# MLP down projection of groups 0 to 2: columns regrouped into a 512-wide prompt product and a shared sample product, with a matching three-part accumulation into the residual

A Trainium2 kernel in raw Bass, reviewed for correctness before it was run.

## The reference

~~~python
import math
import jax, jax.numpy as jnp
from jax import lax
import numpy as np
D_MODEL = 1024
BATCH = 1
SEQ = 512
DEPTH = 2
DEC_BATCH = 8
DEC_SEQ = 8
PAST_LEN = 4096
PAGE_SIZE = 128
CONV_WIDTH = 512
CONV_K = 3
RET_HEADS = 4
RET_DK = 128
RET_DV = 256
RET_QK_WIDTH = RET_HEADS * RET_DK
RET_V_WIDTH = RET_HEADS * RET_DV
RET_CHUNK = 128
MEM_LEN = 256
MEM_HEADS = 4
MEM_HEAD_DIM = 128
MEM_WIDTH = MEM_HEADS * MEM_HEAD_DIM
N_BRANCH = 3
D_FF = 4 * D_MODEL
ROPE_BASE = 10000.0
LN_EPS = 1e-5
GN_EPS = 1e-6
DEEPNORM_ALPHA = (2 * DEPTH) ** 0.25
DEEPNORM_BETA = (8 * DEPTH) ** -0.25
SPLITS = (CONV_WIDTH, CONV_WIDTH, CONV_WIDTH, RET_QK_WIDTH, RET_QK_WIDTH,
          RET_V_WIDTH, RET_V_WIDTH, MEM_WIDTH, N_BRANCH * D_MODEL)
IN_WIDTH = sum(SPLITS)
kernel_name = "hybrid_conv_retention_memory_deepnorm_step"
def layer_norm(x, g, b):
    xf = x.astype(jnp.float32)
    mu = xf.mean(-1, keepdims=True)
    var = jnp.square(xf - mu).mean(-1, keepdims=True)
    y = (xf - mu) * lax.rsqrt(var + LN_EPS) * g.astype(jnp.float32) + b.astype(jnp.float32)
    return y.astype(x.dtype)
def rotary(x, pos):
    half = x.shape[-1] // 2
    inv = ROPE_BASE ** (-jnp.arange(half, dtype=jnp.float32) / half)
    ang = pos.astype(jnp.float32)[:, None] * inv[None, :]
    cos = jnp.cos(ang)[None, :, None, :]
    sin = jnp.sin(ang)[None, :, None, :]
    xf = x.astype(jnp.float32)
    x1, x2 = xf[..., :half], xf[..., half:]
    return jnp.concatenate([x1 * cos - x2 * sin, x1 * sin + x2 * cos], axis=-1)
def short_conv(u, buf, w):
    t = u.shape[1]
    full = jnp.concatenate([buf.astype(u.dtype), u], axis=1)
    y = full[:, 0:t] * w[0]
    for j in range(1, CONV_K):
        y = y + full[:, j:j + t] * w[j]
    return y, full[:, -(CONV_K - 1):]
def retention(q, k, v, s0):
    b, t, h, _ = q.shape
    c = RET_CHUNK if t % RET_CHUNK == 0 else t
    n = t // c
    log_g = jnp.log1p(-jnp.exp2(-5.0 - jnp.arange(h, dtype=jnp.float32)))
    idx = jnp.arange(c, dtype=jnp.float32)
    rel = idx[:, None] - idx[None, :]
    causal = rel >= 0
    dmask = jnp.where(causal[None], jnp.exp(jnp.where(causal, rel, 0.0)[None] * log_g[:, None, None]), 0.0)
    q_decay = jnp.exp((idx + 1.0)[None, :] * log_g[:, None])
    k_decay = jnp.exp((c - 1.0 - idx)[None, :] * log_g[:, None])
    chunk_decay = jnp.exp(c * log_g)
    def to_chunks(a):
        return a.reshape(b, n, c, h, a.shape[-1]).transpose(1, 0, 3, 2, 4)
    def step(s, inp):
        qi, ki, vi = inp
        scores = jnp.einsum('bhid,bhjd->bhij', qi, ki) * dmask[None]
        o = (jnp.einsum('bhij,bhje->bhie', scores, vi)
             + jnp.einsum('bhid,bhde->bhie', qi, s) * q_decay[None, :, :, None])
        s = (s * chunk_decay[None, :, None, None]
             + jnp.einsum('bhjd,bhje->bhde', ki * k_decay[None, :, :, None], vi))
        return s, o
    s_final, o = lax.scan(step, s0, (to_chunks(q), to_chunks(k), to_chunks(v)))
    o = o.transpose(1, 0, 3, 2, 4).reshape(b, t, h, v.shape[-1])
    return o, s_final
def mem_kv(mem, w_mem_kv_l):
    b, m, _ = mem.shape
    kv = mem @ w_mem_kv_l
    k, v = jnp.split(kv, 2, axis=-1)
    return (k.reshape(b, m, MEM_HEADS, MEM_HEAD_DIM), v.reshape(b, m, MEM_HEADS, MEM_HEAD_DIM))
def mem_attention(q, mk, mv):
    s = jnp.einsum('bthd,bmhd->bhtm', q, mk).astype(jnp.float32) * (MEM_HEAD_DIM ** -0.5)
    p = jax.nn.softmax(s, axis=-1).astype(mv.dtype)
    return jnp.einsum('bhtm,bmhd->bthd', p, mv)
def trunk_layer(x, pos, conv_buf, ret_state, mk, mv, w_in, b_gate, conv_w, ret_gn_g,
                w_conv_out, w_ret_out, w_mem_out, w_out, ln1_g, ln1_b, w_up, w_down, ln2_g, ln2_b):
    b, t, _ = x.shape
    split_idx = np.cumsum(np.array(SPLITS))[:-1].tolist()
    proj = x @ w_in
    cb, cc, ch, rq, rk, rv, rg, mq, gl = jnp.split(proj, split_idx, axis=-1)
    conv_y, new_buf = short_conv(cc * ch, conv_buf, conv_w)
    a_out = (cb * conv_y) @ w_conv_out
    q = rotary(rq.reshape(b, t, RET_HEADS, RET_DK), pos)
    k = rotary(rk.reshape(b, t, RET_HEADS, RET_DK), pos) * (RET_DK ** -0.5)
    v = rv.reshape(b, t, RET_HEADS, RET_DV).astype(jnp.float32)
    o, new_state = retention(q, k, v, ret_state.astype(jnp.float32))
    mu = o.mean(-1, keepdims=True)
    var = jnp.square(o - mu).mean(-1, keepdims=True)
    o = ((o - mu) * lax.rsqrt(var + GN_EPS)).reshape(b, t, RET_V_WIDTH) * ret_gn_g.astype(jnp.float32)
    b_out = (jax.nn.silu(rg.astype(jnp.float32)) * o).astype(x.dtype) @ w_ret_out
    m_out = mem_attention(mq.reshape(b, t, MEM_HEADS, MEM_HEAD_DIM), mk, mv).reshape(b, t, MEM_WIDTH) @ w_mem_out
    g = jax.nn.sigmoid((gl + b_gate).astype(jnp.float32)).astype(x.dtype).reshape(b, t, N_BRANCH, D_MODEL)
    merged = g[:, :, 0] * a_out + g[:, :, 1] * b_out + g[:, :, 2] * m_out
    x = layer_norm(DEEPNORM_ALPHA * x + merged @ w_out, ln1_g, ln1_b)
    hdn = jnp.square(jax.nn.relu(x @ w_up))
    x = layer_norm(DEEPNORM_ALPHA * x + hdn @ w_down, ln2_g, ln2_b)
    return x, new_buf, new_state.astype(ret_state.dtype)
def setup_inputs(seed: int = 0) -> dict:
    key = jax.random.key(seed)
    ks = jax.random.split(key, 24)
    f32 = jnp.float32
    nrm = lambda k, shape, scale: jax.random.normal(k, shape, f32) * scale
    return {
        "x_prompt": nrm(ks[0], (BATCH, SEQ, D_MODEL), 1.0),
        "x_sample": nrm(ks[1], (DEC_BATCH, DEC_SEQ, D_MODEL), 1.0),
        "cache_mem_k": nrm(ks[2], (DEPTH, DEC_BATCH, MEM_LEN, MEM_HEADS, MEM_HEAD_DIM), 1.0),
        "cache_mem_v": nrm(ks[3], (DEPTH, DEC_BATCH, MEM_LEN, MEM_HEADS, MEM_HEAD_DIM), 1.0),
        "state_conv": nrm(ks[4], (DEPTH, DEC_BATCH, CONV_K - 1, CONV_WIDTH), 1.0),
        "state_ret": nrm(ks[5], (DEPTH, DEC_BATCH, RET_HEADS, RET_DK, RET_DV), RET_DK ** -0.5),
        "mem_prompt": nrm(ks[6], (BATCH, MEM_LEN, D_MODEL), 1.0),
        "w_in": nrm(ks[7], (DEPTH, D_MODEL, IN_WIDTH), D_MODEL ** -0.5),
        "b_gate": nrm(ks[8], (DEPTH, N_BRANCH * D_MODEL), 0.02),
        "conv_w": nrm(ks[9], (DEPTH, CONV_K, CONV_WIDTH), CONV_K ** -0.5),
        "ret_gn_g": 1.0 + nrm(ks[10], (DEPTH, RET_V_WIDTH), 0.02),
        "w_conv_out": nrm(ks[11], (DEPTH, CONV_WIDTH, D_MODEL), CONV_WIDTH ** -0.5),
        "w_ret_out": nrm(ks[12], (DEPTH, RET_V_WIDTH, D_MODEL), RET_V_WIDTH ** -0.5),
        "w_mem_out": nrm(ks[13], (DEPTH, MEM_WIDTH, D_MODEL), MEM_WIDTH ** -0.5),
        "w_out": nrm(ks[14], (DEPTH, D_MODEL, D_MODEL), DEEPNORM_BETA * D_MODEL ** -0.5),
        "w_mem_kv": nrm(ks[15], (DEPTH, D_MODEL, 2 * MEM_WIDTH), D_MODEL ** -0.5),
        "ln1_g": 1.0 + nrm(ks[16], (DEPTH, D_MODEL), 0.02),
        "ln1_b": nrm(ks[17], (DEPTH, D_MODEL), 0.02),
        "w_up": nrm(ks[18], (DEPTH, D_MODEL, D_FF), D_MODEL ** -0.5),
        "w_down": nrm(ks[19], (DEPTH, D_FF, D_MODEL), DEEPNORM_BETA * D_FF ** -0.5),
        "ln2_g": 1.0 + nrm(ks[20], (DEPTH, D_MODEL), 0.02),
        "ln2_b": nrm(ks[21], (DEPTH, D_MODEL), 0.02),
    }
def reference(x_prompt, x_sample, cache_mem_k, cache_mem_v, state_conv, state_ret, mem_prompt,
              w_in, b_gate, conv_w, ret_gn_g, w_conv_out, w_ret_out, w_mem_out, w_out, w_mem_kv,
              ln1_g, ln1_b, w_up, w_down, ln2_g, ln2_b):
    pos_p = jnp.arange(x_prompt.shape[1], dtype=jnp.int32)
    pos_s = PAST_LEN + jnp.arange(x_sample.shape[1], dtype=jnp.int32)
    bp = x_prompt.shape[0]
    xp, xs = x_prompt, x_sample
    mk_list, mv_list, cp_list, rp_list, cs_list, rs_list = [], [], [], [], [], []
    for l in range(DEPTH):
        lw = (w_in[l], b_gate[l], conv_w[l], ret_gn_g[l], w_conv_out[l], w_ret_out[l], w_mem_out[l],
              w_out[l], ln1_g[l], ln1_b[l], w_up[l], w_down[l], ln2_g[l], ln2_b[l])
        mk_p, mv_p = mem_kv(mem_prompt, w_mem_kv[l])
        conv0 = jnp.zeros((bp, CONV_K - 1, CONV_WIDTH), xp.dtype)
        ret0 = jnp.zeros((bp, RET_HEADS, RET_DK, RET_DV), state_ret.dtype)
        xp, cbuf_p, rst_p = trunk_layer(xp, pos_p, conv0, ret0, mk_p, mv_p, *lw)
        xs, cbuf_s, rst_s = trunk_layer(xs, pos_s, state_conv[l], state_ret[l],
                                        cache_mem_k[l], cache_mem_v[l], *lw)
        mk_list.append(mk_p)
        mv_list.append(mv_p)
        cp_list.append(cbuf_p)
        rp_list.append(rst_p)
        cs_list.append(cbuf_s)
        rs_list.append(rst_s)
    return (xp, xs, jnp.stack(mk_list), jnp.stack(mv_list), jnp.stack(cp_list),
            jnp.stack(rp_list), jnp.stack(cs_list), jnp.stack(rs_list))
_drawn_inputs = setup_inputs
def setup_inputs(seed=0):
    import zlib
    import numpy as np
    out = dict(_drawn_inputs(seed))
    spreads = {}
    factors = {'b_gate': 8.0, 'ret_gn_g': 8.0}
    for name, (base, spread) in spreads.items():
        noise = np.random.default_rng([zlib.crc32(name.encode()), seed]).standard_normal(out[name].shape)
        drawn = base * np.exp(spread * noise) if base else spread * noise
        out[name] = __import__('jax').numpy.asarray(drawn.astype(out[name].dtype))
    for name, factor in factors.items():
        out[name] = (out[name] * factor).astype(out[name].dtype)
    return out
~~~

## The kernel before

This version passed the check below.

Parts that the change does not touch are left out, as marked.

~~~python
import numpy as np
import concourse.bass as bass
from concourse import mybir
F32 = mybir.dt.float32
F32R = mybir.dt.float32r
ALU = mybir.AluOpType
ACT = mybir.ActivationFunctionType
AX = mybir.AxisListType
DEPTH = 2
D = 1024
SEQ, NB, TS = 512, 8, 8
NS = NB * TS
N = NS + SEQ
HALF = N // 2
P = 128
KT = D // P
CW, H, DK, DV, ML = 512, 4, 128, 256, 256
CHUNK = 128
NCH = SEQ // CHUNK
ALPHA = (2 * DEPTH) ** 0.25
LN_EPS, GN_EPS = 1e-5, 1e-6
ATT_SCALE = P ** -0.5
RET_SCALE = DK ** -0.5
LOG_G = [float(np.log1p(-np.exp2(-5.0 - h))) for h in range(H)]
G_CHUNK = [float(np.exp(CHUNK * g)) for g in LOG_G]
G_TS = [float(np.exp(TS * g)) for g in LOG_G]
PAD = NB * (TS + 2) + SEQ + 2
C_CB, C_CC, C_CH, C_RQ, C_MQ, C_GATE = 0, 512, 1024, 1536, 4608, 5120
T_RQK, T_RV, T_RG, T_RO, T_KV, T_MQ, T_CC, T_CH, T_CB = 0, 8, 16, 24, 40, 48, 52, 56, 60
T_AM, T_WO, T_FF, TILES = 64, 96, 104, 168
STATE_RING = 6
GRP = NB // 2
GT = GRP * TS
KV_RING = 5
SHIFT_TILES = 3
RING = 4
PIECE = KT * P
K_COS = 0
K_SIN = K_COS + N
K_DMP = K_SIN + N
K_DMS = K_DMP + H * P
K_QDP = K_DMS + H * NS
K_QDS = K_QDP + H * P
K_KDP = K_QDS + H * NS
K_KDS = K_KDP + H
K_ID = K_KDS + H * GRP
K_MEAN = K_ID + P
K_ALL = K_MEAN + P
V_BG, V_GN, V_CONV, V_LG1, V_LB1, V_LG2, V_LB2 = 0, 24, 32, 44, 52, 60, 68
V_ALL = 76
SIDE = [[], [], [], []]
# ... lines 52 to 56 left out
SIDE[0] += [("sc", "s")] + [("kvs", _i) for _i in range(NB)]
SIDE[1] += [("kt", "s")] + [("kvs", _i) for _i in range(NB)]
SIDE[2] += [("o", "s"), ("ot", "s")]
for _h in range(H):
    for _b in (0, 1):
        SIDE[2 * (_h % 2) + _b] += [("qk", _h), ("pt", _h)] + [("pv", _h)] * (_b == 0)
SIDE[0] += [("pt", "s"), ("vt", "s")]
SIDE[1] += [("pv", "s")]
SIDE[3] += [("qk", "s")]
for _x in range(2):
    SIDE[0] += [("shift", _x), ("mean", _x)]
    SIDE[1] += [("shift", _x), ("mean", _x)]
    SIDE[2] += [("sq", _x)]
    SIDE[3] += [("sq", _x)]
def use(l, bank, tag):
    return l * len(SIDE[bank]) + SIDE[bank].index(tag) + 1
def layers(nc, xT, memT, kT_cache, v_cache, conv_state, ret_state, w_in, w_conv_out, w_ret_out,
           w_mem_out, w_out, w_mem_kv, w_up, w_down, vectors, table,
           yT, kT_new, v_new, conv_new, ret_prompt, ret_sample):
    at = [(nc.sbuf_base + 31) // 32 * 32]
    def place(name, shape, dt, offset=None):
        size = 4 * int(np.prod(shape[1:]))
        if offset is None:
            offset, at[0] = at[0], at[0] + (size + 31) // 32 * 32
        return nc.alloc_sbuf_tensor_at(name, shape, dt, offset=offset)
    def here():
        return at[0]
    stage = place("stage", [P, 2, KT, 2 * P], F32)
    w_hi = place("w_hi", [P, RING, PIECE], F32R)
    w_lo = place("w_lo", [P, RING, PIECE], F32R)
    x_hi = place("x_hi", [P, KT, N], F32R)
    x_lo = place("x_lo", [P, KT, N], F32R)
    a_bhi = here()
    b_hi = place("b_hi", [P, KT, N], F32R)
    a_blo = here()
    b_lo = place("b_lo", [P, KT, N], F32R)
    rot = place("rot", [P, 2, 2, N], F32, a_bhi)
    oT = place("oT", [P, KT, N], F32, a_bhi)
    sil = place("sil", [P, KT, N], F32, a_blo)
    a_r = here()
    r = place("r", [P, KT, N], F32)
    kn = place("kn", [P, H * P], F32, a_r)
    qd = place("qd", [P, H, P], F32, a_r + 2048)
    sc = place("sc", [P, H, P], F32, a_r + 4096)
    kb1 = place("kb1", [P, H * P], F32, a_r + 6144)
    S = place("S", [P, H, DV], F32, a_r + 8192)
    on = place("on", [P, H, DV], F32, a_r + 12288)
    prod = place("prod", [P, 512], F32, a_r + 16384)
    a_g = here()
    gate = place("gate", [P, 4, N], F32)
    place("gate_rest", [P, 4096 - 4 * N], F32)
    s_in_g = place("s_in_g", [P, H, DV], F32, a_g + 16 * N)
    up = place("up", [P, 2, PAD], F32, a_g)
    a_c = here()
    place("C", [P, 11776], F32)
    def c_at(name, shape, dt, first):
        return place(name, shape, dt, a_c + 4 * first)
    qT = c_at("qT", [P, H, N], F32, 0)
    kT = c_at("kT", [P, H, N], F32, 2304)
    v = c_at("v", [P, 5, H * DV], F32, 4608)
    km = c_at("km", [P, H, ML], F32, 9728)
    vm = c_at("vm", [P, 2, CW], F32, 10752)
    s_in_c = c_at("s_in_c", [P, 2, H, DV], F32, 9728)
    s_in_v = c_at("s_in_v", [P, 2, H, DV], F32, 7680)
    q_of = c_at("q_of", [P, NB, H, GT], F32, 5632)
    s_in_w = c_at("s_in_w", [P, H, DV], F32, 6656)
    mt_hi = c_at("mt_hi", [P, KT, ML], F32R, 0)
    mt_lo = c_at("mt_lo", [P, KT, ML], F32R, 2304)
    mt_raw = c_at("mt_raw", [P, KT, ML], F32, 4608)
    mq = c_at("mq", [P, H, N], F32, 0)
    cc = c_at("cc", [P, H, N], F32, 2304)
    pr = c_at("pr", [P, 2, 4, ML], F32, 4608)
    mq_of = c_at("mq_of", [P, NB, H, GT], F32, 4608)
    p_of = c_at("p_of", [P, NB, 2, H, GT], F32, 0)
    pr_s = c_at("pr_s", [P, 2, ML], F32, 5632)
    pT = c_at("pT", [P, 2, SEQ], F32, 6656)
    ov = c_at("ov", [P, 2 * P], F32, 6656)
    kv_c = c_at("kv_c", [P, 2, 1024], F32, 7680)
# ... lines 135 to 173 left out
    gp = nc.alloc_psum_tensor("gp", [P, 4, 512], F32)
    qb = nc.alloc_psum_tensor("qb", [P, 4, 512], F32)
# ... lines 176 to 235 left out
    def tile_is_done(eng, l, t):
        eng.wait_ge(tile_done, l * TILES + t + 1 + RING)
    block_cm = nc.Block()
    block = block_cm.__enter__()
    @block.sync
    def _(sp):
        def load(l, t, half, src):
            sp.wait_ge(split_done, l * TILES + t + 2)
            rows = src.shape[0] * src.shape[1] // P
            sp.dma_start(stage[:, half, 0:rows, :], src.rearrange("l (k p) c -> p (l k) c", p=P)).then_inc(stage_full[half], 16)
# ... lines 246 to 282 left out
    def _(pool):
        pool.sem_inc(split_done, RING)
        def split_four(l, first, rows=(KT, KT)):
            n = l * TILES + first
            for s in range(RING):
                pool.wait_ge(tile_done, n + s + 1)
                if s % 2 == 0:
                    pool.wait_ge(stage_full[s // 2], l * (TILES * 4) + first * 4 + 16)
                pool.sem_inc(split_begun, 1)
                nk = rows[s // 2]
                raw = stage[:, s // 2, 0:nk, (s % 2) * P:(s % 2 + 1) * P]
                hi, lo = (w[:, s, 0:nk * P].rearrange("p (k c) -> p k c", k=nk) for w in (w_hi, w_lo))
                nc.gpsimd.tensor_scalar(hi, raw, 1.0, 1.0, ALU.mult, ALU.mult).then_inc(hi_done, 1)
                pool.wait_ge(hi_done, n + s + 1)
                for k in range(0, nk, 2):
                    ins = nc.gpsimd.tensor_tensor(lo[:, k:k + 2, :], raw[:, k:k + 2, :],
                                                  hi[:, k:k + 2, :].bitcast(F32), ALU.subtract)
                ins.then_inc(split_done, 1)
        def centre(l, x):
            pool.wait_ge(rest_in, l * 6 + 3 * x + 3)
            for k in range(KT):
                nc.gpsimd.tensor_tensor(r[:, k, :], r[:, k, :], racc[:, :], ALU.subtract).then_inc(centred, 1)
        def layer(l, last):
            with pool.Fori(0, T_AM // RING - 1) as it:
                split_four(l, it * RING + RING)
            with pool.Fori(0, (T_WO - T_AM) // RING) as it:
                split_four(l, it * RING + T_AM, rows=(KT, KT // 2))
            with pool.Fori(0, (T_FF - T_WO) // RING + 1) as it:
                split_four(l, it * RING + T_WO)
            centre(l, 0)
            with pool.Fori(0, (TILES - T_FF) // RING - 1 - last) as it:
                split_four(l, it * RING + T_FF + RING)
            if not last:
                split_four(l, TILES - RING + RING)
            else:
                split_four(l, TILES - RING)
            centre(l, 1)
        split_four(0, 0)
        with pool.Fori(0, DEPTH - 1) as l:
            layer(l, False)
        layer(DEPTH - 1, True)
    @block.tensor
    def _(pe):
        mm = nc.tensor.matmul
        pe.sem_inc(tile_done, RING)
        def product(l, t, half_t, i, hi, lo, nk=KT, wait_k=None, within=None):
            pe.wait_ge(split_done, l * TILES + t + 1 + RING)
            pe.wait_ge(pair_free[i % 2], l * (TILES // 2) + half_t + 1)
            n, last = 0, None
            for k in range(nk):
                if wait_k is not None:
                    wait_k(k)
                for w, x in ((w_hi, hi), (w_hi, lo), (w_lo, hi)):
                    for half in range(2):
                        last = mm(gp[:, 2 * (i % 2) + half, 0:HALF], w[:, i % 4, k * P:(k + 1) * P],
                                  x(k, half), start=(n == 0), stop=(n == 3 * nk - 1))
                    n += 1
                if within is not None and k == nk // 2 - 1:
                    within()
            last.then_inc(tile_done, 1)
        def half_product(l, t, part):
            i = t % 2
            if part == 0:
                pe.wait_ge(split_done, l * TILES + t + 1 + RING)
                pe.wait_ge(pair_free[i], l * (TILES // 2) + t // 2 + 1)
            for k in range(part * KT // 2, (part + 1) * KT // 2):
                for n, (w, x) in enumerate(((w_hi, x_hi), (w_hi, x_lo), (w_lo, x_hi))):
                    for half in range(2):
                        last = mm(gp[:, 2 * i + half, 0:HALF], w[:, t % 4, k * P:(k + 1) * P],
                                  x[:, k, half * HALF:(half + 1) * HALF], start=(k == n == 0),
                                  stop=(k == KT - 1 and n == 2))
            if part == 1:
                last.then_inc(tile_done, 1)
        def two_products(l, t, half_t, hi, lo, wait_k):
            behind = 3
            for step in range(KT + behind):
                for i, k in enumerate((step, step - behind)):
                    if not 0 <= k < KT:
                        continue
                    if k == 0:
                        pe.wait_ge(split_done, l * TILES + t + i + 1 + RING)
                        pe.wait_ge(pair_free[i], l * (TILES // 2) + half_t + 1)
                    if i == 0:
                        wait_k(k)
                    for n, (w, x) in enumerate(((w_hi, hi), (w_hi, lo), (w_lo, hi))):
                        for half in range(2):
                            last = mm(gp[:, 2 * i + half, 0:HALF], w[:, i, k * P:(k + 1) * P], x(k, half),
                                      start=(k == n == 0), stop=(k == KT - 1 and n == 2))
                    if k == KT - 1:
                        last.then_inc(tile_done, 1)
        def tiles_of(buf, first=None):
            def get(k, half):
                if first is None:
                    return buf[:, k, half * HALF:(half + 1) * HALF]
                return buf[:, bass.ds(first + k, 1), half * HALF:(half + 1) * HALF].rearrange("p a b -> p (a b)")
            return get
        X = (tiles_of(x_hi), tiles_of(x_lo))
        B = (tiles_of(b_hi), tiles_of(b_lo))
        M = (tiles_of(m_hi), tiles_of(m_lo))
        def take(l, bank, tag):
            pe.wait_ge(side_free[bank], use(l, bank, tag))
        def f32(out, lhsT, rhs, start=True, stop=True, shared=False):
            return mm(out, lhsT, rhs, start=start, stop=stop, **({"skip_group_check": True} if shared else {}))
        def transpose(out, in_, p=P):
            return nc.tensor.transpose(out, in_, ident[0:p, 0:p])
        def flip(out, in_, p=P):
            return f32(out, in_, ident[0:p, 0:p])
        with pe.Fori(0, DEPTH) as l:
            two_products(l, T_RQK, T_RQK // 2, *X, wait_k=lambda k: pe.wait_ge(x_ready, l * 16 + k + 1))
            for i in range(2, 8):
                product(l, T_RQK + i, (T_RQK + i) // 2, i, *X)
            with pe.Fori(0, 2) as j:
                for i in (0, 2):
                    pe.wait_ge(split_done, l * TILES + j * 4 + T_RV + i + 2 + RING)
                    for t in (1, 2, 3, 4, 0):
                        first = 0 if t == 0 else NS + (t - 1) * P
                        if t == 1:
                            pe.wait_ge(pair_free[0], l * (TILES // 2) + j * 2 + (T_RV + i) // 2 + 1)
                        elif t == 0:
                            pe.wait_ge(pair_free[1], l * (TILES // 2) + j * 2 + (T_RV + i) // 2 + 1)
                        out = gp[:, 2, 0:2 * P] if t == 0 else gp[:, (t - 1) // 2, (t - 1) % 2 * 2 * P:((t - 1) % 2 + 1) * 2 * P]
                        n = 0
# ... lines 405 to 409 left out
                        if t == 4:
                            last.then_inc(values_done, 1)
                    last.then_inc(tile_done, 2)
            def swish(i, part):
                half_product(l, T_RG + i, part)
# ... lines 415 to 559 left out
            for i in range(4):
                t = T_KV + i
                pe.wait_ge(split_done, l * TILES + t + 1 + RING)
                pe.wait_ge(pair_free[i % 2], l * (TILES // 2) + t // 2 + 1)
                n = 0
                for k in range(KT):
                    for w, x in ((w_hi, mt_hi), (w_hi, mt_lo), (w_lo, mt_hi)):
                        last = mm(gp[:, 2 * (i % 2), 0:ML], w[:, i, k * P:(k + 1) * P], x[:, k, :],
                                  start=(n == 0), stop=(n == 3 * KT - 1))
                        n += 1
                last.then_inc(tile_done, 1)
            for i in (0, 2):
                t = T_KV + 4 + i
                pe.wait_ge(split_done, l * TILES + t + 2 + RING)
                for m in range(2):
                    pe.wait_ge(pair_free[m], l * (TILES // 2) + t // 2 + 1)
                    n = 0
                    for k in range(KT):
                        for x, w in ((mt_hi, w_hi), (mt_hi, w_lo), (mt_lo, w_hi)):
                            last = mm(gp[:, 2 * m, 0:2 * P], x[:, k, m * P:(m + 1) * P],
                                      w[:, i:i + 2, k * P:(k + 1) * P], start=(n == 0), stop=(n == 3 * KT - 1))
                            n += 1
                last.then_inc(tile_done, 2)
            with pe.Fori(0, 4) as j:
                for i in range(4):
                    product(l, j * 4 + T_MQ + i, j * 2 + (T_MQ + i) // 2, i, *X)
            Z = (tiles_of(b_hi, 0), tiles_of(b_lo, 0))
            Y = (tiles_of(b_hi, 4), tiles_of(b_lo, 4))
            def gate_of(n, within=None):
                t = T_AM + 4 * (n // 2) + n % 2
                product(l, t, t // 2, n % 2, *X, within=within)
# ... lines 591 to 618 left out
            def sample_qk(*samples):
                for b in samples:
# ... lines 621 to 625 left out
                    for h in range(H):
                        last = f32(qb[h * GT:(h + 1) * GT, 3, g * ML:(g + 1) * ML], mq_of[:, b, h, :],
                                   kv_slot(b)[:, h * ML:(h + 1) * ML], start=(b == 0), stop=(b == NB - 1), shared=True)
                    last.then_inc(side_full[3] if b == NB - 1 else kv_used, 1)
            def sample_pt():
                pe.wait_ge(p_ready, l * 5 + 5)
# ... lines 632 to 635 left out
            def sample_pv(*samples):
                for b in samples:
# ... lines 638 to 643 left out
                    for m in range(2):
                        for h in range(H):
                            last = f32(qb[h * GT:(h + 1) * GT, 1, g * P:(g + 1) * P], p_of[:, b, m, h, :],
                                       kv_slot(i)[:, m * CW + h * P:m * CW + (h + 1) * P],
                                       start=(b == m == 0), stop=(b == NB - 1 and m == 1), shared=True)
                    last.then_inc(side_full[1] if b == NB - 1 else kv_used, 1)
            def sample_vt():
                drained(pe, l, 1, ("pv", "s"))
# ... lines 652 to 695 left out
            for n in range(10, 16, 2):
# ... lines 697 to 699 left out
                out_of(n + 1)
            def average(banks, rows, start=True, stop=True):
                for half, bank in enumerate(banks):
                    last = f32(qb[:, bank, 0:HALF], per_d, rows[:, half * HALF:(half + 1) * HALF], start=start, stop=stop)
                    if stop:
                        last.then_inc(side_full[bank], 1)
            def norm_shift(x):
                pe.wait_ge(sum_ready, l * 4 + 2 * x + 1)
                for bank in (0, 1):
                    take(l, bank, ("shift", x))
                average((0, 1), racc)
            def norm_stats(x):
                pe.wait_ge(sum_ready, l * 4 + 2 * x + 2)
                for bank in (0, 1):
                    take(l, bank, ("mean", x))
                average((0, 1), dacc, stop=False)
                pe.wait_ge(sq_added, l * 12 + 6 * x + 6)
                for bank in (2, 3):
                    take(l, bank, ("sq", x))
                average((2, 3), sqacc, stop=False)
                pe.wait_ge(d_ready, l * 16 + 8 * x + 8)
                average((0, 1), r[:, KT - 1, :], start=False)
                pe.wait_ge(sq_ready, l * 16 + 8 * x + 8)
                average((2, 3), sq[:, (KT - 1) % 2, :], start=False)
            for i in range(8):
                if i == SHIFT_TILES + 1:
                    norm_shift(0)
                product(l, T_WO + i, (T_WO + i) // 2, i, *M,
                        wait_k=(lambda k: pe.wait_ge(m_ready, l * 8 + k + 1)) if i == 0 else None)
            norm_stats(0)
            def mlp(g, first=False, last=False):
                if first:
                    two_products(l, T_FF, T_FF // 2, *X, wait_k=lambda k: pe.wait_ge(x_ready, l * 16 + 8 + k + 1))
                for i in range(2 * first, 8):
                    product(l, g * 16 + T_FF + i, g * 8 + (T_FF + i) // 2, i, *X)
                for i in range(8):
                    if last and i == SHIFT_TILES + 1:
                        norm_shift(1)
                    product(l, g * 16 + T_FF + 8 + i, g * 8 + (T_FF + 8 + i) // 2, i, *B,
                            wait_k=(lambda k: pe.wait_ge(hid_ready, l * 32 + g * 8 + k + 1 + 2)) if i == 0 else None)
            mlp(0, first=True)
            with pe.Fori(1, 3) as g:
                mlp(g)
            mlp(3, last=True)
            norm_stats(1)
    @block.scalar
    def _(act):
        act_fn = nc.scalar.activation
        for k in range(KT):
            act.dma_start(r[:, k, :], xT[k * P:(k + 1) * P, :]).then_inc(x_in[k], 16)
        act.dma_start(table_sb[:, :], table).then_inc(table_in, 16)
        def free_pair(ins, i):
            ins.then_inc(pair_free[i % 2], 1)
        def gate_tile(l, t, i, br, tile):
            tile_is_done(act, l, t)
            ins = act_fn(halves(gate[:, i, :]), pair(i % 2), ACT.Sigmoid, bias=vcol(V_BG + br * KT + tile))
            free_pair(ins, i)
        with act.Fori(0, DEPTH) as l:
            act.wait_ge(x_ready, l * 16 + 8)
            act.dma_start(vec[:, :], vectors[bass.ds(l, 1), :, :].rearrange("l p c -> (l p) c")).then_inc(vec_in, 16)
            act.dma_start(hist[:, :, :, :].rearrange("p a b c -> p (a b c)"),
                          conv_state[bass.ds(l, 1), :, :].rearrange("l p c -> (l p) c")).then_inc(hist_in, 16)
            for i in range(8):
                tile_is_done(act, l, T_RQK + i)
                act.wait_ge(rot_done, l * 8 + i + 1)
                act_fn(halves(rot[:, i % 2, 0, :]), pair(i % 2), ACT.Copy)
                act_fn(halves(rot[0:64, i % 2, 1, :]), gp[64:128, 2 * (i % 2):2 * (i % 2) + 2, 0:HALF], ACT.Copy)
                act_fn(halves(rot[64:128, i % 2, 1, :]), gp[0:64, 2 * (i % 2):2 * (i % 2) + 2, 0:HALF],
                       ACT.Copy).then_inc(rot_in, 1)
                act.wait_ge(rot_in, l * 8 + i + 1)
                act.sem_inc(pair_free[i % 2], 1)
            def state_in(j):
                b = j // 2 + GRP * (j % 2)
# ... lines 773 to 776 left out
            for i in range(4):
                cols = slice(i * 2 * P, (i + 1) * 2 * P)
                act.wait_ge(values_done, l * 4 + i + 1)
                act_fn(v[:, 1:5, cols], gp[:, 0:2, :].rearrange("p a (b c) -> p (a b) c", b=2), ACT.Copy).then_inc(v_ready, 1)
                act.wait_ge(v_ready, l * 8 + 2 * i + 1)
                act.sem_inc(pair_free[0], 1)
                tile_is_done(act, l, T_RV + 2 * i + 1)
                act_fn(v[:, 0, cols], gp[:, 2, 0:2 * P], ACT.Copy).then_inc(v_ready, 1)
                act.wait_ge(v_ready, l * 8 + 2 * i + 2)
                act.sem_inc(pair_free[1], 1)
            def sigmoid(i):
                tile_is_done(act, l, T_RG + i)
                if i >= 2:
                    act.wait_ge(pair_free[i % 2], l * (TILES // 2) + (T_RG + i - 2) // 2 + 2)
                act_fn(halves(tmp[:, i % 2, :]), pair(i % 2), ACT.Sigmoid).then_inc(sig_in, 1)
            def root(c, n):
# ... lines 793 to 849 left out
            for i in range(4):
                if i == 0:
                    act.wait_ge(pair_free[1], l * (TILES // 2) + (T_RO + 7) // 2 + 2)
                gate_tile(l, T_RO + 8 + i, i, 1, 4 + i)
            for i in range(4):
                tile_is_done(act, l, T_KV + i)
                act_fn(km[:, i, :], gp[:, 2 * (i % 2), 0:ML], ACT.Copy).then_inc(km_ready, 1)
                act.wait_ge(km_ready, l * 8 + i + 1)
                act.sem_inc(pair_free[i % 2], 1)
            for i in (0, 2):
                tile_is_done(act, l, T_KV + 5 + i)
                for m in range(2):
                    act_fn(vm[:, m, i * P:(i + 2) * P], gp[:, 2 * m, 0:2 * P], ACT.Copy).then_inc(km_ready, 1)
                    act.wait_ge(km_ready, l * 8 + 4 + i + m + 1)
                    act.sem_inc(pair_free[m], 1)
# ... lines 865 to 889 left out
            def conv_gate(n):
                t = T_AM + 4 * (n // 2) + n % 2
                if n >= 4:
                    act.wait_ge(pair_free[n % 2], l * (TILES // 2) + (t - 8 + 2) // 2 + 2)
                gate_tile(l, t, n % 4, 0 if n < KT else 2, n % KT)
            def exps(n, banks, width, p, out):
# ... lines 896 to 985 left out
            def relu_tile(g, i):
                tile_is_done(act, l, g * 16 + T_FF + i)
                act.wait_ge(hid_ready, l * 32 + g * 8 + i + 1)
                act_fn(halves(relu[:, i % 2, :]), pair(i % 2), ACT.Relu).then_inc(relu_in, 1)
                act.wait_ge(relu_in, l * 32 + g * 8 + i + 1)
# ... lines 991 to 1000 left out
    def _(dve):
        vec_ = nc.vector
        steps = [0]
        def link(ins):
            steps[0] += 1
            ins.then_inc(dve_step, 1)
            dve.wait_ge(dve_step, steps[0])
        def split(hi, lo, x):
            link(vec_.tensor_copy(hi, x))
            return vec_.tensor_tensor(lo, x, hi.bitcast(F32), ALU.subtract)
# ... lines 1011 to 1021 left out
        with dve.Fori(0, DEPTH) as l:
            dve.sem_clear(dve_step)
            steps[0] = 0
            for i in range(8):
# ... lines 1026 to 1028 left out
                link(vec_.tensor_tensor(rot[:, i % 2, 1, :], rot[:, i % 2, 1, :], table_sb[:, K_SIN:K_SIN + N], ALU.mult))
                vec_.tensor_tensor(dst, rot[:, i % 2, 0, :], rot[:, i % 2, 1, :], ALU.add).then_inc(rot_done, 1)
            def swish(i):
                dve.wait_ge(sig_in, l * 8 + i + 1)
# ... lines 1033 to 1035 left out
            def spread(c, groups):
# ... lines 1037 to 1043 left out
                link(ins)
                vec_.tensor_scalar(ve[:, 0:groups], mv[:, 0:groups, 1], GN_EPS, None, ALU.add).then_inc(var_in, 1)
            def group_norm(c, groups):
                n = c if c != "s" else NCH
# ... lines 1048 to 1071 left out
            def gated(k):
# ... lines 1073 to 1076 left out
                link(vec_.tensor_copy(b_hi[:, k, NS:N], t))
                vec_.tensor_tensor(b_lo[:, k, NS:N], t, b_hi[:, k, NS:N].bitcast(F32), ALU.subtract).then_inc(b_ready, 1)
            def masked_queries():
                link(vec_.memset(q_of[:, :, :, :], 0.0))
# ... lines 1081 to 1164 left out
            drained(dve, l, 2, ("ot", "s"))
            split(b_hi[:, :, 0:NS], b_lo[:, :, 0:NS], p8).then_inc(b_ready, 1)
            dve.wait_ge(mem_in, l * 16 + 16)
            split(mt_hi[:, :, :], mt_lo[:, :, :], mt_raw[:, :, :]).then_inc(mem_split, 1)
# ... lines 1169 to 1176 left out
            for i in range(4):
# ... lines 1178 to 1189 left out
                vec_.tensor_tensor(upr[:, 2 + HALF - NS:2 + SEQ], gp[:, b0 + 1, 0:HALF], c3[:, HALF:N],
                                   ALU.mult).then_inc(pair_free[i % 2], 1)
                dve.wait_ge(pair_free[i % 2], l * (TILES // 2) + (T_CH + i) // 2 + 2)
                link(vec_.tensor_copy(tail[:, i, 0:2 * NB].rearrange("p (b t) -> p b t", b=NB), us[:, :, TS:TS + 2]))
                link(vec_.tensor_copy(tail[:, i, 2 * NB:2 * NB + 2], upr[:, SEQ:SEQ + 2]))
# ... lines 1195 to 1203 left out
            for i in range(4):
                tile_is_done(dve, l, T_CB + i)
                vec_.tensor_tensor(halves(cc[:, i, :]), pair(i % 2), halves(cc[:, i, :]), ALU.mult).then_inc(pair_free[i % 2], 1)
                dve.wait_ge(pair_free[i % 2], l * (TILES // 2) + (T_CB + i) // 2 + 2)
                split(b_hi[:, i, :], b_lo[:, i, :], cc[:, i, :]).then_inc(z_ready, 1)
            def maxima(n, view, rows):
                link(vec_.reduce_max(mx[:, n % 2, 0:rows], view, axis=AX.X))
                vec_.tensor_scalar(nb[:, n % 2, 0:rows], mx[:, n % 2, 0:rows], -ATT_SCALE, None, ALU.mult).then_inc(nb_ready, 1)
            def scores(b0):
                return qb[:, b0:b0 + 2, :].rearrange("p a (b c) -> p (a b) c", b=2)
# ... lines 1214 to 1232 left out
            def branch_out(br, n):
                t, m, i = T_AM + 16 * br + 4 * (n // 2) + 2 + n % 2, n, n % 4
                tile_is_done(dve, l, t)
                vec_.tensor_tensor(halves(tmp[:, i % 2, :]), pair(i % 2), halves(gate[:, i, :]),
                                   ALU.mult).then_inc(pair_free[i % 2], 1)
                dve.wait_ge(pair_free[i % 2], l * (TILES // 2) + t // 2 + 2)
                link(vec_.tensor_tensor(r[:, m, :], r[:, m, :], tmp[:, i % 2, :], ALU.add))
                if br == 1:
# ... lines 1241 to 1286 left out
            def statistics(x, m, link):
# ... lines 1288 to 1290 left out
                def shifted(k):
                    dve.wait_ge(d_ready, d0 + k)
                    dve.sem_inc(d_ready, 1)
                def add(k):
                    dve.wait_ge(d_ready, d0 + k + 1)
                    ins = vec_.tensor_tensor(dacc[:, :], dacc[:, :], r[:, k, :], ALU.add)
# ... lines 1297 to 1300 left out
                def add_square(k):
# ... lines 1302 to 1304 left out
                    vec_.tensor_tensor(sqacc[:, :], sq[:, 0, :] if k == 1 else sqacc[:, :], sq[:, k % 2, :],
                                       ALU.add).then_inc(sq_added, 1)
                if m == 1:
                    link(vec_.tensor_tensor(racc[:, :], r[:, 0, :], r[:, 1, :], ALU.add))
                elif m == 2:
                    vec_.tensor_tensor(racc[:, :], racc[:, :], r[:, 2, :], ALU.add).then_inc(sum_ready, 1)
                elif m == 3:
                    dve.wait_ge(shift_in, l * 2 + x + 1)
# ... lines 1313 to 1338 left out
            for m in range(KT):
# ... lines 1340 to 1343 left out
                tile_is_done(dve, l, t)
                vec_.tensor_tensor(halves(r[:, m, :]), halves(r[:, m, :]), pair(m % 2), ALU.add).then_inc(pair_free[m % 2], 1)
                dve.wait_ge(pair_free[m % 2], l * (TILES // 2) + t // 2 + 2)
                statistics(0, m, link)
            def norm(x):
                for half in range(2):
# ... lines 1350 to 1352 left out
                    vec_.scalar_tensor_tensor(var[:, cols], qb[:, 2 + half, 0:HALF], LN_EPS, shift[:, cols],
                                              ALU.add, ALU.subtract).then_inc(lvar_in, 1)
                for half in range(2):
                    cols = slice(half * HALF, (half + 1) * HALF)
                    dve.wait_ge(lstd_in, l * 4 + 2 * x + half + 1)
                    ins = vec_.reciprocal(inv[:, cols], var[:, cols])
                link(ins)
                for bank in (2, 3):
                    dve.sem_inc(side_free[bank], 1)
                g, b = ((V_LG1, V_LB1), (V_LG2, V_LB2))[x]
                def low(k):
                    dve.wait_ge(xh_in, l * 16 + 8 * x + k + 1)
                    vec_.scalar_tensor_tensor(x_lo[:, k, :], r[:, k, :], vcol(b + k), x_hi[:, k, :].bitcast(F32),
                                              ALU.add, ALU.subtract).then_inc(x_ready, 1)
                for k in range(KT):
                    dve.wait_ge(centred, l * 16 + 8 * x + k + 1)
                    vec_.scalar_tensor_tensor(r[:, k, :], r[:, k, :], vcol(g + k), inv[:, :], ALU.mult,
                                              ALU.mult).then_inc(y1_ready, 1)
                    if k:
                        low(k - 1)
                low(KT - 1)
            norm(0)
            base = steps[0]
            def group(g, first_step, last):
                n = [0]
                def glink(ins):
                    n[0] += 1
                    ins.then_inc(dve_step, 1)
                    dve.wait_ge(dve_step, first_step + n[0])
                for i in range(8):
                    dve.wait_ge(relu_in, l * 32 + g * 8 + i + 1)
                    t = relu[:, i % 2, :]
                    glink(vec_.tensor_tensor(t, t, t, ALU.mult))
                    glink(vec_.tensor_copy(b_hi[:, i, :], t))
                    vec_.tensor_tensor(b_lo[:, i, :], t, b_hi[:, i, :].bitcast(F32), ALU.subtract).then_inc(hid_ready, 1)
                dve.wait_ge(r_ready, l * 8 + 8)
                for m in range(KT):
                    if last:
                        less_shift(m, glink)
                    tile_is_done(dve, l, g * 16 + T_FF + 8 + m)
                    vec_.tensor_tensor(halves(r[:, m, :]), halves(r[:, m, :]), pair(m % 2), ALU.add).then_inc(pair_free[m % 2], 1)
                    if last:
                        dve.wait_ge(pair_free[m % 2], l * (TILES // 2) + g * 8 + (T_FF + 8 + m) // 2 + 2)
                        statistics(1, m, glink)
                return n[0]
            with dve.Fori(0, 3) as g:
                per = group(g, g * 16 + base, False)
                assert per == 16
            n_last = group(3, base + 3 * per, True)
            steps[0] = base + 3 * per + n_last
            norm(1)
            dve.wait_ge(x_ready, l * 16 + 24)
    block_cm.__exit__(None, None, None)
def state_loads(slot):
    return len(range(slot, NB, STATE_RING))
def kv_loads(slot):
    return len(range(slot, 2 * NB, KV_RING))
def shape_table():
    t = np.zeros((P, K_ALL), np.float32)
    pos = np.concatenate([np.tile(4096 + np.arange(TS), NB), np.arange(SEQ)]).astype(np.float32)
    inv = (10000.0 ** (-np.arange(64, dtype=np.float64) / 64)).astype(np.float32)
    ang = (pos[None, :] * inv[:, None]).astype(np.float32).astype(np.float64)
    t[:, K_COS:K_COS + N] = np.concatenate([np.cos(ang)] * 2)
    t[:, K_SIN:K_SIN + N] = np.concatenate([-np.sin(ang), np.sin(ang)])
    g = np.array(LOG_G)
    j, i = np.arange(P)[:, None, None], np.arange(P)[None, None, :]
    keep = np.where(i >= j, np.exp(np.maximum(i - j, 0) * g[None, :, None]), 0.0) * RET_SCALE
    t[:, K_DMP:K_DMP + H * P] = keep.reshape(P, -1)
    js, is_ = j[:NS], i[:, :, :NS]
    same = (js // TS == is_ // TS)
    t[:NS, K_DMS:K_DMS + H * NS] = (keep[:NS, :, :NS] * same).reshape(NS, -1)
    t[:, K_QDP:K_QDP + H * P] = np.exp((np.arange(P)[None] + 1.0) * g[:, None]).reshape(1, -1)
    t[:, K_QDS:K_QDS + H * NS] = np.exp((np.arange(NS)[None] % TS + 1.0) * g[:, None]).reshape(1, -1)
    t[:, K_KDP:K_KDP + H] = np.exp((CHUNK - 1.0 - np.arange(P))[:, None] * g[None]) * RET_SCALE
    kd = np.exp((TS - 1.0 - np.arange(NS) % TS)[:, None, None] * g[None, None]) * RET_SCALE
    own = (np.arange(NS)[:, None] // TS % GRP == np.arange(GRP)[None])[:, :, None]
    t[:NS, K_KDS:K_KDS + H * GRP] = (kd * own).reshape(NS, -1)
    t[:, K_ID:K_ID + P] = np.eye(P)
    t[:, K_MEAN:K_MEAN + P] = 1.0 / D
    return t
def kernel(**inputs):
    import concourse.bacc as bacc
    from concourse.bass_utils import run_bass_kernel_spmd
    a = {k: np.asarray(x) for k, x in inputs.items()}
# ... lines 1437 to 1439 left out
    ins = {
        "xT": c(np.concatenate([a["x_sample"].reshape(NS, D), a["x_prompt"].reshape(SEQ, D)]).T),
        "memT": c(a["mem_prompt"].reshape(ML, D).T),
        "kT_cache": c(a["cache_mem_k"].transpose(0, 1, 4, 3, 2).reshape(DEPTH, NB, P, H * ML)),
# ... lines 1444 to 1456 left out
    args = [nc.dram_tensor(f"in_{n}", x.shape, F32, kind="ExternalInput").ap() for n, x in ins.items()]
    args += [nc.dram_tensor(f"out_{n}", s, F32, kind="ExternalOutput").ap() for n, s in outs.items()]
# ... lines 1459 to 1469 left out
~~~

## The change

For the first three MLP groups of each layer, the down projection stops splitting the 576 tokens into two halves of 288. Instead it streams the 512 prompt columns as one full-bank product and handles the 64 sample columns separately. The sample high and low activation parts go through one matmul by way of a combined view `b_both`, so each K tile takes five matmuls instead of six. The vector engine then adds the prompt bank and the two sample partial sums into `r`; the last group keeps the old path.

~~~diff
--- before.py
+++ after.py
@@ -89,8 +89,9 @@
     a_bhi = here()
     b_hi = place("b_hi", [P, KT, N], F32R)
     a_blo = here()
     b_lo = place("b_lo", [P, KT, N], F32R)
+    b_both = place("b_both", [P, 2, KT, N], F32R, a_bhi)
     rot = place("rot", [P, 2, 2, N], F32, a_bhi)
     oT = place("oT", [P, KT, N], F32, a_bhi)
     sil = place("sil", [P, KT, N], F32, a_blo)
     a_r = here()
@@ -352,8 +353,21 @@
                                   x[:, k, half * HALF:(half + 1) * HALF], start=(k == n == 0),
                                   stop=(k == KT - 1 and n == 2))
             if part == 1:
                 last.then_inc(tile_done, 1)
+        def wide_product(l, t, half_t, i, wait_k):
+            pe.wait_ge(split_done, l * TILES + t + 1 + RING)
+            pe.wait_ge(pair_free[i % 2], l * (TILES // 2) + half_t + 1)
+            long, short = gp[:, 2 * (i % 2), 0:SEQ], gp[:, 2 * (i % 2) + 1, 0:2 * NS]
+            for k in range(KT):
+                wait_k(k)
+                hi, lo = (w[:, i % 4, k * P:(k + 1) * P] for w in (w_hi, w_lo))
+                mm(long, hi, b_hi[:, k, NS:N], start=(k == 0), stop=False)
+                mm(long, hi, b_lo[:, k, NS:N], start=False, stop=False)
+                mm(short.rearrange("p (a b) -> p a b", a=2), hi, b_both[:, :, k, 0:NS], start=(k == 0), stop=False)
+                mm(long, lo, b_hi[:, k, NS:N], start=False, stop=(k == KT - 1))
+                last = mm(short[:, 0:NS], lo, b_hi[:, k, 0:NS], start=False, stop=(k == KT - 1), skip_group_check=True)
+            last.then_inc(tile_done, 1)
         def two_products(l, t, half_t, hi, lo, wait_k):
             behind = 3
             for step in range(KT + behind):
                 for i, k in enumerate((step, step - behind)):
@@ -732,8 +746,13 @@
                     two_products(l, T_FF, T_FF // 2, *X, wait_k=lambda k: pe.wait_ge(x_ready, l * 16 + 8 + k + 1))
                 for i in range(2 * first, 8):
                     product(l, g * 16 + T_FF + i, g * 8 + (T_FF + i) // 2, i, *X)
                 for i in range(8):
+                    if not last:
+                        wide_product(l, g * 16 + T_FF + 8 + i, g * 8 + (T_FF + 8 + i) // 2, i,
+                                     (lambda k: pe.wait_ge(hid_ready, l * 32 + g * 8 + k + 1 + 2)) if i == 0
+                                     else (lambda k: None))
+                        continue
                     if last and i == SHIFT_TILES + 1:
                         norm_shift(1)
                     product(l, g * 16 + T_FF + 8 + i, g * 8 + (T_FF + 8 + i) // 2, i, *B,
                             wait_k=(lambda k: pe.wait_ge(hid_ready, l * 32 + g * 8 + k + 1 + 2)) if i == 0 else None)
@@ -1389,16 +1408,22 @@
                 for m in range(KT):
                     if last:
                         less_shift(m, glink)
                     tile_is_done(dve, l, g * 16 + T_FF + 8 + m)
+                    if not last:
+                        glink(vec_.tensor_tensor(r[:, m, 0:NS], r[:, m, 0:NS], gp[:, 2 * (m % 2) + 1, 0:NS], ALU.add))
+                        vec_.tensor_tensor(r[:, m, NS:N], r[:, m, NS:N], gp[:, 2 * (m % 2), 0:SEQ], ALU.add)
+                        vec_.tensor_tensor(r[:, m, 0:NS], r[:, m, 0:NS], gp[:, 2 * (m % 2) + 1, NS:2 * NS],
+                                           ALU.add).then_inc(pair_free[m % 2], 1)
+                        continue
                     vec_.tensor_tensor(halves(r[:, m, :]), halves(r[:, m, :]), pair(m % 2), ALU.add).then_inc(pair_free[m % 2], 1)
                     if last:
                         dve.wait_ge(pair_free[m % 2], l * (TILES // 2) + g * 8 + (T_FF + 8 + m) // 2 + 2)
                         statistics(1, m, glink)
                 return n[0]
             with dve.Fori(0, 3) as g:
-                per = group(g, g * 16 + base, False)
-                assert per == 16
+                per = group(g, g * 24 + base, False)
+                assert per == 24
             n_last = group(3, base + 3 * per, True)
             steps[0] = base + 3 * per + n_last
             norm(1)
             dve.wait_ge(x_ready, l * 16 + 24)
~~~

## The check

The check is the build for the chip, then a run in the instruction-level simulator with its race detector on. The run must end, and the outputs must be finite and agree with the reference within bounds. The ways it can end:

A. it passes
B. a data race: two accesses to the same memory (SBUF, PSUM or DRAM) that nothing orders, a PSUM bank conflict among them
C. a semaphore race: a wait that different increments can meet, or an increment or clear that is not ordered with a wait and can change what the wait sees
D. deadlock or hang: instructions wait on each other for ever, whether the build finds the cycle, the simulator stops, or the run times out
E. NaN or inf turns up in an output or on the way
F. wrong values: finite, but they differ from the reference by more than the check allows
G. a read of memory that was never written or still holds another tile's data, or an access out of bounds
H. the build refuses the kernel: no space, an operand or instruction that the hardware rules do not allow, or a check of the builder such as low-precision accumulation
I. the chip stops the program with an error

## The review, before the run

**PSUM accumulation of the short bank (least trusted).** The pair-wide matmul writes columns 0:128 with `start=(k == 0), stop=False`. The low-weight matmul adds to `short[:, 0:NS]` with `start=False` and `skip_group_check=True`.
- At k=0 the start clears the bank's bits, overwrites columns 0:128 and sets their bits. The low-weight matmul therefore accumulates on 0:64, and k=1..7 accumulate everywhere. By written-bits the values are right.
- In `wide_product`, no checked matmul on this bank carries `stop=True`. The only stop sits on the matmul that skips the group check.
- If the tool kept a group open because of that, the `start` of tile i+2 or the read by the vector engine could be refused.
- The existing `sample_pv` also leaves columns unstopped: its only stop is at `b == NB - 1 and m == 1`, and the bank is read and restarted afterwards. All of its matmuls skip the check, though, so the precedent is partial.
- The Trainium skill's PSUM page says the last-matmul flag has no effect on hardware.

**Long bank.** `gp[:, 2 * (i % 2), 0:SEQ]` is 512 fp32, exactly one bank and the documented column limit. It has one start at k=0 and one stop on the last of 24 matmuls, all on the same region. Safe.

**Algebra.** Long sums hi·b_hi, hi·b_lo and lo·b_hi. Short 0:64 holds hi·b_hi + lo·b_hi, and 64:128 holds hi·b_lo. The vector engine adds both into `r[:, m, 0:NS]` and long into `r[:, m, NS:N]`. Sample columns come first in N, so the mapping is right.

**Alias `b_both`.** `b_hi` takes 4·8·576 = 18432 bytes, a multiple of 32, so `b_lo` starts directly after it. Index 1 of `[P, 2, KT, N]` is therefore exactly `b_lo`. The middle step of 4608 elements fits a 16-bit field. The view is F32R, as are the tensors actually written.

**Activations ready.** At i=0 each k waits for `hid_ready >= l*32+g*8+k+1+2`. That increment sits on the `b_lo` write, which follows the linked `b_hi` write. Later tiles rely on PE program order. Group g+1 rewrites `b_hi` only after `relu_in`, which follows a later PE tile. Safe.

**Weights.** The slot is `i % 4`. The tile index g·16+112+i is congruent to i mod 4. `tile_done` rides on the last matmul issued, one per tile as before, so Pool's ring counts hold.

**Bank handoff.** PE waits for `pair_free[i % 2]` at the same count as `product`. The vector engine gives one increment per tile, on its third add. The second add has no increment of its own, but in-order completion covers it. The old code relies on the same rule, for example `rot_in` on the last of three ACT copies. While the pair is being read, PE writes only the other two banks.

**Residual `r`.** The first and third adds touch the same 64 columns and are separated by `glink`. The second add is disjoint from both. The next group's adds on the same m come after 16 linked steps, which also order the last add of the previous group. `less_shift` in group 3 is covered the same way.

**`dve_step` counts.** Per group there are 2·8 links for the hidden tiles and 8 new ones, so 24. `g * 24 + base`, the assertion and `base + 3 * per` all agree. Group 3 computes its own `n_last`, and the semaphore is cleared at the start of each layer.

**Which groups change.** PE runs `mlp(0)`, `Fori(1, 3)` and `mlp(3, last=True)`. The vector engine runs `Fori(0, 3)` and then group 3. Both use the new layout for 0..2 and the old one for 3, so no tile is read in the wrong layout.

**Operands.** Each vector add has one PSUM and one SBUF input, both from partition 0. `short.rearrange` matches the `[P, 2, 64]` moving operand. No unwritten PSUM column is read.

**Numerics.** The same three split terms are summed in a different order, so the change is at rounding level.

Chances: A 0.78, B 0.04, C 0.02, D 0.02, E 0.01, F 0.03, G 0.04, H 0.05, I 0.01.

Forecast: A

## The result

The version read memory that it had not written, or went out of bounds.

~~~text
RuntimeError: Attempt to read data for sbuf tensor b_both_56 (id: 13) accessed memory that's potentially conflicting with
  - b_hi_54 (line 81, 
~~~

## The repair

A later version passed the same check. Against the failing version:

~~~diff
--- before.py
+++ after.py
@@ -81,22 +81,21 @@
         return nc.alloc_sbuf_tensor_at(name, shape, dt, offset=offset)
     def here():
         return at[0]
     stage = place("stage", [P, 2, KT, 2 * P], F32)
     w_hi = place("w_hi", [P, RING, PIECE], F32R)
     w_lo = place("w_lo", [P, RING, PIECE], F32R)
     x_hi = place("x_hi", [P, KT, N], F32R)
     x_lo = place("x_lo", [P, KT, N], F32R)
     a_bhi = here()
-    b_hi = place("b_hi", [P, KT, N], F32R)
-    a_blo = here()
-    b_lo = place("b_lo", [P, KT, N], F32R)
-    b_both = place("b_both", [P, 2, KT, N], F32R, a_bhi)
+    b_both = place("b_both", [P, 2, KT, N], F32R)
+    a_blo = a_bhi + 4 * KT * N
+    b_hi, b_lo = b_both[:, 0], b_both[:, 1]
     rot = place("rot", [P, 2, 2, N], F32, a_bhi)
     oT = place("oT", [P, KT, N], F32, a_bhi)
     sil = place("sil", [P, KT, N], F32, a_blo)
     a_r = here()
     r = place("r", [P, KT, N], F32)
     kn = place("kn", [P, H * P], F32, a_r)
     qd = place("qd", [P, H, P], F32, a_r + 2048)
     sc = place("sc", [P, H, P], F32, a_r + 4096)
     kb1 = place("kb1", [P, H * P], F32, a_r + 6144)
@@ -357,21 +356,24 @@
         def wide_product(l, t, half_t, i, wait_k):
             pe.wait_ge(split_done, l * TILES + t + 1 + RING)
             pe.wait_ge(pair_free[i % 2], l * (TILES // 2) + half_t + 1)
             long, short = gp[:, 2 * (i % 2), 0:SEQ], gp[:, 2 * (i % 2) + 1, 0:2 * NS]
             for k in range(KT):
                 wait_k(k)
                 hi, lo = (w[:, i % 4, k * P:(k + 1) * P] for w in (w_hi, w_lo))
                 mm(long, hi, b_hi[:, k, NS:N], start=(k == 0), stop=False)
                 mm(long, hi, b_lo[:, k, NS:N], start=False, stop=False)
-                mm(short.rearrange("p (a b) -> p a b", a=2), hi, b_both[:, :, k, 0:NS], start=(k == 0), stop=False)
+                if k < KT - 1:
+                    mm(short.rearrange("p (a b) -> p a b", a=2), hi, b_both[:, :, k, 0:NS], start=(k == 0), stop=False)
                 mm(long, lo, b_hi[:, k, NS:N], start=False, stop=(k == KT - 1))
-                last = mm(short[:, 0:NS], lo, b_hi[:, k, 0:NS], start=False, stop=(k == KT - 1), skip_group_check=True)
+                last = mm(short[:, 0:NS], lo, b_hi[:, k, 0:NS], start=False, stop=False, skip_group_check=True)
+                if k == KT - 1:
+                    last = mm(short.rearrange("p (a b) -> p a b", a=2), hi, b_both[:, :, k, 0:NS], start=False, stop=True)
             last.then_inc(tile_done, 1)
         def two_products(l, t, half_t, hi, lo, wait_k):
             behind = 3
             for step in range(KT + behind):
                 for i, k in enumerate((step, step - behind)):
                     if not 0 <= k < KT:
                         continue
                     if k == 0:
                         pe.wait_ge(split_done, l * TILES + t + i + 1 + RING)
~~~

## Which parts matter

Each of these was run through the same check:

- only the part of the repair at lines 366 to 368 (from `mm(short.rearrange("p (a b) -> p a b", a=2), hi, b_both[:, :, k, 0:NS]`) of the failing version: read memory that it had not written, or went out of bounds, as before

## Why

**The fault.** The change adds one more allocation over the bytes of `b_hi` and `b_lo`: `b_both = place("b_both", [P, 2, KT, N], F32R, a_bhi)`. `place` ends in `nc.alloc_sbuf_tensor_at`, so `b_both` is a separate tensor at an old address, not a view of `b_hi` and `b_lo`. In the printed code it has one placement and one use, the read `b_both[:, :, k, 0:NS]` in `wide_product`. The change adds no write through that name.

**Order of events.** The first use falls in layer 0, group 0, tile i = 0, k = 0.
- The tensor engine waits for `hid_ready` to reach 0·32 + 0·8 + 0 + 1 + 2 = 3.
- That wait follows the vector engine's `glink(vec_.tensor_copy(b_hi[:, i, :], t))` and its subtract into `b_lo[:, i, :]` for hidden tile 0. The bytes are therefore written, and the write is ordered before the read.
- Those bytes were written as `b_hi` and `b_lo`. The first two matmuls read their prompt columns as `b_hi` and `b_lo`. The third reads their sample columns as `b_both`.
- The tool refuses: `Attempt to read data for sbuf tensor b_both_56` is `potentially conflicting with` `b_hi_54`.

The printed message breaks off inside its list, so whether `b_lo` follows is not seen.

**The addresses were right.** `b_hi` takes 4·8·576 = 18432 bytes per partition, a multiple of 32. Index 1 of `b_both` therefore starts exactly where `b_lo` starts. Neither bounds nor missing data is at fault; the read goes through a tensor that does not own the bytes. The older overlay `rot` sits at `a_bhi` too, but ScalarE writes it as `rot` and VectorE reads it as `rot`.

**What removes it.** The first hunk of the repair makes `b_both` the one allocation behind these three names and sets `b_hi, b_lo = b_both[:, 0], b_both[:, 1]`. Every write to `b_hi` or `b_lo` is then a write to `b_both`, so writer and reader share one tensor. `a_blo = a_bhi + 4 * KT * N` is the same address as before, and `sil` stays where it was. No byte moves. The hunk gives the tool the ownership that the code relied on.

**What does not.** The second hunk covers lines 366 to 368 of the failing version. It moves the last pair-wide matmul behind the low-weight one and puts `stop=True` on it. Run alone, it fails as before, so it does not cure this error by itself. It sums the same terms in another order.

**Not settled.** The first hunk alone was not run. The message names a read of `b_both` but not the instruction; by the code the first such read is at k = 0 of the first wide tile, before any short-bank group ends. Whether the old grouping, where the only stop sat on a matmul with `skip_group_check=True`, would have been refused next is not shown. The first hunk is the part that answers the message, but it was not run by itself. The pair of hunks is what passed.

## On a chip

No harm from this is expected on a chip: the bytes are the right ones and `hid_ready` orders the writes before the read. The Trainium skill's SBUF page describes an operand as a start address with step and count pairs, so no tensor name would reach the engine. This rests on that page and the code; nothing was run on a chip.

## The review in hindsight

The step that went wrong is the alias paragraph: "Index 1 of `[P, 2, KT, N]` is therefore exactly `b_lo`" and "The view is F32R, as are the tensors actually written." The arithmetic is correct. The second sentence even separates the tensor that is read from the tensors that are written, and then checks only their dtype.

The paragraph took equal addresses to be enough, and called `b_both` a view. It is not one: `place` ends in `nc.alloc_sbuf_tensor_at`, which makes a new tensor. Listing the uses of `b_both` would have shown one placement, one read and no write in the change. Comparing it with `rot`, which is written under its own name before it is read, would have shown that `b_both` is used in a different way.

The unwritten-read check near the end covered only PSUM ("No unwritten PSUM column is read"). The doubt went to the short bank's stop flag instead. Reworking that flag alone left the failure unchanged, and G was given 0.04.

## What to carry to other kernels

When a change places a second tensor over an existing one, list the writes and reads of each name. Correct offsets are not enough: this simulator refused a read through an overlay whose bytes had been written under another tensor's name. Where two buffers must also be read as one, allocate the whole and make the parts slices of it. That was part of the version that passed, and it kept the same addresses.
